# A change to a kernel

A Trainium2 kernel in Tile. Each change is traced through the code before it is run; then its result is given, and at the end why.

## The inputs

From the reference program:

~~~python
D_MODEL = 1024
BATCH = 1
SEQ = 256
DEPTH = 1
CHUNK = 64
GLA_HEADS = 4
GLA_DK = 64
GLA_DV = 128
GLA_GATE_RANK = 16
GLA_TAU = 16.0
ATT_HEADS = 8
ATT_DH = 64
IDX_HEADS = 8
IDX_DH = 32
TOPK_MAX = 256
Q_BLOCK = CHUNK
REL_BUCKETS = 32
REL_MAX_DIST = 128
N_GROUPS = 4
EXPERTS_PER_GROUP = 8
N_EXPERTS = N_GROUPS * EXPERTS_PER_GROUP
EXPERT_TOPK = 2
D_EXPERT = 128
EPS = 1e-6
GLA_QK_W = GLA_HEADS * GLA_DK
GLA_V_W = GLA_HEADS * GLA_DV
ATT_W = ATT_HEADS * ATT_DH
IDX_Q_W = IDX_HEADS * IDX_DH
SPLITS = (GLA_QK_W, GLA_QK_W, GLA_V_W, GLA_V_W, GLA_GATE_RANK, ATT_W, ATT_W, ATT_W, IDX_Q_W, IDX_DH, IDX_HEADS, D_MODEL, D_MODEL)
D_IN = 2 * GLA_QK_W + 2 * GLA_V_W + GLA_GATE_RANK + 3 * ATT_W + IDX_Q_W + IDX_DH + IDX_HEADS + 2 * D_MODEL
DEPTH_2 = 2
N_A_LAYERS = DEPTH_2 // 2
N_B_LAYERS = DEPTH_2 - N_A_LAYERS
D_FF = 2816
D_RNN = 1344
N_LRU_BLOCKS = 16
LRU_BLOCK = D_RNN // N_LRU_BLOCKS
CONV_WIDTH = 4
LRU_C = 8.0
N_HEADS = 16
HEAD_DIM = 64
Q_BLOCK_2 = 128
def setup_inputs(seed=0):
    out = dict(first_inputs(seed))
    for name, value in second_inputs(seed + 1).items():
        if name != "x":
            out[name + "_2"] = value
    return out
def setup_inputs(seed=0):
    import zlib
    import numpy as np
    out = dict(_drawn_inputs(seed))
    spreads = {}
    factors = {'g_gla': 4.161,
     'g_q': 8.0,
     'g_k': 8.0,
     'b_re': 8.0,
     'rg_b_a_2': 21.656,
     'rg_b_x_2': 8.0,
     'rel_bias': 3.267,
     'b_rg': 6.391,
     'ffn1_post_g_2': 2.727,
     'ffn2_post_g_2': 3.395,
     'kv_norm_g_2': 2.914}
    for name, (base, spread) in spreads.items():
        noise = np.random.default_rng([zlib.crc32(name.encode()), seed]).standard_normal(out[name].shape)
        drawn = base * np.exp(spread * noise) if base else spread * noise
        out[name] = jnp.asarray(drawn.astype(out[name].dtype))
    for name, factor in factors.items():
        out[name] = (out[name] * factor).astype(out[name].dtype)
    return out
~~~

## The kernel

This version passes the check below. Parts that the changes do not touch are left out, as marked.

~~~python
import math
from contextlib import ExitStack
import numpy as np
import concourse.bass as bass
import concourse.tile as tile
from concourse import mybir
F32 = mybir.dt.float32
FR = mybir.dt.float32r
I32 = mybir.dt.int32
ALU = mybir.AluOpType
AF = mybir.ActivationFunctionType
AX = mybir.AxisListType
PSUM = bass.MemoryType.PSUM
D = 1024
T = 256
FF = 2816
NJ = FF // 256
RNN = 1344
RT = 11
RP = RT * 128
BLK = 84
FA = (2, 2)
TAIL = {('ffn1', 0): 4, ('ffn2', 0): 4, ('ffn1', 1): 3, ('ffn2', 1): 4}
EPS = 1e-6
NEG = -1.0e30
FILL = -3.0e38
MARK = -3.3e38
PAIRS = [(m, k) for m in range(RT) for k in range(RT)
# ... lines 29 to 31 left out
SP = np.cumsum([0, 256, 256, 512, 512, 16, 512, 512, 512, 256, 32, 8, 1024, 1024])
(QA, KA, VA, RA, ALR, QB, KB, VB, QI, KI, WI, GA, GB) = [int(v) for v in SP[:-1]]
def _cols(w, c0, n=256):
    return w.reshape(8, 128, -1)[:, :, c0:c0 + n].transpose(1, 0, 2).reshape(128, -1)
def _rows(w, r0, nk):
    return w[r0:r0 + 128 * nk].reshape(nk, 128, -1).transpose(1, 0, 2).reshape(128, -1)
def _rows4(w, c0):
    return w.reshape(4, 128, 1024)[:, :, c0:c0 + 512].transpose(1, 0, 2).reshape(128, -1)
def _bucket():
    rel = np.arange(-255, 257)
    n = np.abs(rel)
    nf = np.maximum(n, 1).astype(np.float32)
    large = 8 + (np.log(nf / np.float32(8)) / np.float32(math.log(16)) * np.float32(8)).astype(np.int32)
    large = np.minimum(large, 15)
    return np.where(rel > 0, 16, 0) + np.where(n < 8, n, large)
def constants():
# ... lines 48 to 61 left out
    ]
    cst = np.ascontiguousarray(np.concatenate([np.asarray(a, np.float32) for a in parts], 1))
    oh = np.ascontiguousarray((np.arange(32)[:, None] == _bucket()[None, :]).astype(np.float32))
    return cst, oh, np.eye(128, dtype=np.float32)
C_ID, C_LT, C_TS, C_TI, C_CI, C_CA, C_AD, C_IO, C_ON, C_W4, C_W8, C_GO = (
    0, 128, 256, 384, 512, 514, 642, 770, 1282, 1410, 1414, 1422)
BG = ['g_mix', 'g_ffn', 'kv_norm_g_2'] + [f'{n}{l}' for l in range(2) for n in (
    'ffn1_pre_g_2', 'ffn1_post_g_2', 'mix_pre_g_2', 'mix_post_g_2', 'ffn2_pre_g_2', 'ffn2_post_g_2')]
def pack(i):
    i = {k: np.asarray(v) for k, v in i.items()}
    w = i['w_in'][0]
    z = lambda *s: np.zeros(s, np.float32)
    ch = []
    for j in range(2):
# ... lines 76 to 79 left out
    ch.append(_cols(misc, 0))
    for c0, n in ((KA, 1), (VA, 2), (QA, 1), (RA, 2), (QB, 2), (KB, 2)):
        for j in range(n):
            ch.append(_cols(w, c0 + 256 * j))
    for nm, c0 in (('w_br_gla', GA), ('w_br_att', GB)):
# ... lines 85 to 95 left out
    def ffn(n, l):
        g, u, d = (i[f'{n}_w_{s}_2'][l] for s in ('gate', 'up', 'down'))
        for j in range(NJ):
            ch.append(_cols(g, 256 * j))
            ch.append(_cols(u, 256 * j))
            if 2 <= j < NJ + 2 - TAIL[n, l]:
                ch.append(_rows(d, 256 * (j - 2), 2))
        for j in range(NJ - TAIL[n, l], NJ):
            ch.append(_rows(d, 256 * j, 2))
# ... lines 105 to 140 left out
    cst, oh, idn = constants()
    def rt(v):
        v = v.reshape(-1, RNN)
        v = np.concatenate([v, z(v.shape[0], RP - RNN)], 1)
        return v.reshape(-1, RT, 128).transpose(2, 0, 1).reshape(128, -1)
    par = np.concatenate([rt(i['rg_conv_w_2'][0]), rt(i['rg_conv_b_2'][0]), rt(i['rg_b_a_2'][0]),
                          rt(i['rg_b_x_2'][0]), rt(i['rg_lambda_2'][0])], 1)
    bg = np.stack([i[n].reshape(-1) if n in i else i[n[:-1]][int(n[-1])] for n in BG])
    bs = np.concatenate([i['b_rg'][0], i['b_re'][0], i['b_fgate_2']])[None]
    out = {
# ... lines 151 to 153 left out
        'gc': np.stack([i['g_gla'][0], np.tile(i['g_q'][0], 2), np.tile(i['g_k'][0], 2)], 1),
# ... lines 155 to 161 left out
def build(tc, A, out, dbg=None, stop=None, lookback=(5, 8, 8)):
    nc = tc.nc
    dbg = dbg or (lambda name, ap: None)
    with ExitStack() as ctx:
        _build(tc, nc, A, out, dbg, stop, lookback, ctx)
def _build(tc, nc, A, out, dbg, stop, wbufs, ctx):
    E = ctx.enter_context
    V, S, G, PE = nc.vector, nc.scalar, nc.gpsimd, nc.tensor
    cp = E(tc.tile_pool(name="cp", bufs=1))
    mm = E(tc.tile_pool(name="mm", bufs=2, space=PSUM))
    wr = E(tc.tile_pool(name="wr", bufs=wbufs[0]))
    wh = E(tc.tile_pool(name="wh", bufs=wbufs[1]))
    wl = E(tc.tile_pool(name="wl", bufs=wbufs[2]))
    sm = E(tc.tile_pool(name="sm", bufs=4))
    tp = E(tc.tile_pool(name="tp", bufs=3))
    gp = E(tc.tile_pool(name="gp", bufs=2))
    xp = E(tc.tile_pool(name="xp", bufs=1))
    dr = E(tc.tile_pool(name="dr", bufs=1, space=bass.MemoryType.DRAM))
    def pm(tag="A"):
        return mm.tile([128, 512], F32, name="ps" + tag)
    def wide(tag):
        return [pm(tag), pm(tag)]
    def half(tag="half"):
        return tp.tile([128, 512], F32, name=tag, bufs={"half": 3, "hA": 4, "hC": 4}[tag])
    def accs2():
        return [[pm("C"), pm("C")], [pm("D"), pm("D")]]
    def bcast_rows(ap, n):
        return bass.AP(tensor=ap.tensor, offset=ap.offset, ap=[[0, 128], [1, n]])
    ci = [0]
    class Chunk:
        def __init__(self, nk, eng="AVAV", pool=None):
# ... lines 193 to 196 left out
            for q in range(2):
                hi = (pool or wh).tile([128, 1024], FR, name="hi")
                lo = (pool or wl).tile([128, 1024], FR, name="lo")
                rq = wr.tile([128, 1024], F32, name="raw")
# ... lines 201 to 205 left out
                (V if eng[2 * q + 1] == "V" else G).tensor_tensor(lo, rq, hi.bitcast(F32), op=ALU.subtract)
                self.t.append(tuple(z.rearrange("p (k n) -> p k n", k=self.per) for z in (hi, lo)))
        def at(self, k, c0, n):
            return tuple(z[:, k % self.per, c0:c0 + n] for z in self.t[k // self.per])
    class Plain:
        def __init__(self, hi, lo):
            self.t = (hi, lo)
        def at(self, k, c0, n):
            return tuple(z[:, k, c0:c0 + n] for z in self.t)
    def split(hi, lo, src):
        S.copy(hi, src)
        V.tensor_tensor(lo, src, hi.bitcast(F32), op=ALU.subtract)
    def mm3(o, a, b, first, last):
        PE.matmul(o, a[0], b[0], start=first, stop=False)
        PE.matmul(o, a[0], b[1], start=False, stop=False)
        PE.matmul(o, a[1], b[0], start=False, stop=last)
    def mmf(o, a, b, first=True, last=True):
        PE.matmul(o, a, b, start=first, stop=last)
    def turn(o, a, eye):
        if eye is idt:
            PE.transpose(o, a, idt)
        else:
            mmf(o, a, eye)
    def ix(w, *s):
        return tuple(q[s] for q in w)
    h = cp.tile([128, 2, D], F32, name="h")
    xr = A['x'].rearrange("(a p) d -> p a d", p=128)
    idt = cp.tile([128, 128], F32, name="idt")
    nc.sync.dma_start(h[:, 0], xr[:, 0])
    cst = cp.tile([128, A['cst'].shape[1]], F32, name="cst")
    mhalf = cp.tile([128, 8], F32, name="mhalf")
    V.memset(mhalf, -0.5)
    S.activation(sm.tile([128, 8], F32, name="m8"), mhalf, AF.Square)
    flip = cst[:, C_ID:C_ID + 128]
    ones = cst[:, C_ON:C_ON + 128]
    def gain(name):
        t = gp.tile([128, D], F32, name="g")
        nc.sync.dma_start(t, bcast_rows(A['bg'][BG.index(name):BG.index(name) + 1], D))
        return t
    def rsq(y, v, n):
        G.tensor_tensor(y, v, mhalf[:, 0:n], op=ALU.pow)
    def rstd(parts, mul=1.0, meanwhile=lambda j: None):
        ss = sm.tile([128, 2], F32, name="ss")
        v = sm.tile([128, 1], F32, name="v")
        y = sm.tile([128, 1], F32, name="y")
        for j, p_ in enumerate(parts):
            junk = tp.tile([128, 512], F32, name="junk", bufs=1)
# ... lines 253 to 260 left out
    def transpose_split(src, dst, tt, k0, ptag="B"):
        p = pm(ptag)
        p4 = p.rearrange("p (k t) -> p k t", k=4)
        for k in range(4):
            PE.transpose(p4[:, k], src[:, k * 128:k * 128 + 128], idt)
        s = (slice(None), slice(k0, k0 + 4), slice(tt * 128, tt * 128 + 128))
        split(dst[0][s], dst[1][s], p4)
    def hnorm(tt):
        return rstd([h[:, tt, 0:512], h[:, tt, 512:1024]])
    def pre_a(tt, gb, r=None):
        parts = []
        for hf in range(2):
            s = slice(hf * 512, hf * 512 + 512)
            o = half()
            V.tensor_tensor(o, h[:, tt, s], gb[:, s], op=ALU.mult)
            parts.append(o)
        r = r or hnorm(tt)
        V.tensor_scalar(parts[0], parts[0], r, None, op0=ALU.mult)
        S.activation(parts[1], parts[1], AF.Copy, scale=r)
        return parts, r
    def pre_b(tt, parts, dst, ptag="B"):
        for hf in range(2):
            transpose_split(parts[hf], dst, tt, hf * 4, ptag)
    def pre(tt, gb, dst):
        pre_b(tt, pre_a(tt, gb)[0], dst)
    def newx(n="x"):
        return xp.tile([128, 8, T], FR, name=n + "h"), xp.tile([128, 8, T], FR, name=n + "l")
    def ws(o, W, c0, x, nk=8):
        for k in range(nk):
            mm3(o, W.at(k, c0, 128), ix(x, slice(None), k), k == 0, k == nk - 1)
    def ts(o, x, tt, W, c0, n, nk=8):
        for k0 in range(0, nk, 4):
            for a, b in ((0, 0), (0, 1), (1, 0)):
                for k in range(k0, k0 + 4):
                    mmf(o, x[a][:, k, tt * 128:tt * 128 + 128], W.at(k, c0, n)[b], a + b + k == 0,
                        a == 1 and k == nk - 1)
    def kchunk(eng="AVAV"):
        return Chunk(8, eng)
    def attend_a(qT_, kT_, g4, qt, bias, op, add=None):
        nk = 128 * (qt + 1)
        ps = [pm("A").rearrange("p (a k) -> p a k", a=2) for _ in range(2)]
        for a in range(2):
            for pq in range(2):
                r0 = 64 * pq
                mmf(ps[pq][:, a, 0:nk], qT_[r0:r0 + 64, g4 * 2 + a, qt * 128:qt * 128 + 128],
                    kT_[r0:r0 + 64, g4 * 2 + a, 0:nk])
        out = []
        for pq in range(2):
            lg = half(("hA", "hC")[pq]).rearrange("p (a k) -> p a k", a=2)[:, :, 0:nk]
            mx = sm.tile([128, 2], F32, name="mx2")
            sr = sm.tile([128, 2], F32, name="sr2")
            for a in range(2):
                V.tensor_tensor_reduce(out=lg[:, a], in0=ps[pq][:, a, 0:nk], in1=bias(pq, a), scale=1.0, scalar=FILL,
                                       op0=op, op1=ALU.max, accum_out=mx[:, a:a + 1])
            if add is None:
                V.tensor_scalar(mx, mx, -1.0, None, op0=ALU.mult)
            else:
                V.tensor_tensor(mx, mx, add(pq), op=ALU.add)
                V.scalar_tensor_tensor(mx, mx, -1.0, add(pq), op0=ALU.mult, op1=ALU.add)
            for a in range(2):
                S.activation(lg[:, a], lg[:, a], AF.Exp, bias=mx[:, a:a + 1], accum_out=sr[:, a:a + 1])
            V.reciprocal(sr, sr)
            for a in range(2):
# ... lines 324 to 326 left out
    def attend_b(lgs, v, g4, qt, out_split, eye, tag="C"):
        nk = 128 * (qt + 1)
        po_ = pm(tag)
        PT = []
        for pq in range(2):
            p = pm("B")
            for kt in range(qt + 1):
                for j in range(2):
                    turn(p[:, (kt * 2 + j) * 128:(kt * 2 + j) * 128 + 128], lgs[pq][:, j, kt * 128:kt * 128 + 128], eye)
            t = half(("hA", "hC")[pq])
            S.copy(t[:, 0:2 * nk], p[:, 0:2 * nk])
            PT.append(t)
        for a in range(2):
            for kt in range(qt + 1):
                for pq in range(2):
                    hh = g4 * 4 + 2 * a + pq
                    r0 = 64 * pq
                    mmf(po_[r0:r0 + 64, a * 128:a * 128 + 128], v[:, kt, hh * 64:hh * 64 + 64],
                        PT[pq][:, (kt * 2 + a) * 128:(kt * 2 + a) * 128 + 128], kt == 0, kt == qt)
        s = (slice(None), slice(g4 * 2, g4 * 2 + 2), slice(qt * 128, qt * 128 + 128))
        split(out_split[0][s], out_split[1][s], po_[:, 0:256].rearrange("p (a q) -> p a q", a=2))
    par = cp.tile([128, A['par'].shape[1]], F32, name="par")
    bs = cp.tile([128, 52], F32, name="bs")
    wrt = cp.tile([128, 8, 36], F32, name="wrt")
    wfh = cp.tile([128, 8, 16], FR, name="wfh")
    wfl = cp.tile([128, 8, 16], FR, name="wfl")
    gb = gain('g_mix')
    nc.sync.dma_start(idt, A['idn'])
    X = newx()
    pre(0, gb, X)
    def late_params():
        nc.scalar.dma_start(wrt.rearrange("p k n -> p (k n)"), A['wr'])
        nc.scalar.dma_start(par, A['par'])
        t = half()[:, 0:128]
        nc.scalar.dma_start(t, A['wf'])
        split(wfh, wfl, t.rearrange("p (k n) -> p k n", k=8))
    with ExitStack() as fctx:
        FE = fctx.enter_context
        fb = FE(tc.tile_pool(name="fb", bufs=1))
        ft = FE(tc.tile_pool(name="ft", bufs=2))
        sb_ = FE(tc.tile_pool(name="sb", bufs=1))
        prod = sb_.tile([128, 8, T], F32, name="prod")
        vb = gp.tile([128, D], F32, name="g").rearrange("p (a n) -> p a n", a=2)
        lctx = ExitStack()
        lb = lctx.enter_context(tc.tile_pool(name="lb", bufs=1))
        todo, side = [], []
        def fill(n=1, m=0):
            for _ in range(n):
                if todo:
                    todo.pop(0)()
                for _ in range(m):
                    if side:
                        side.pop(0)()
        def add_ts(nj, tag, done):
            W, ps = [], []
            for tt in range(2):
                for j in range(nj):
                    def f(tt=tt, j=j):
                        if tt == 0:
                            W.append(kchunk("AVAP"))
                        if j == 0 and (nj == 2 or tt == 0):
                            ps.append(pm(tag))
                        c0 = (j if nj == 2 else tt) * 256
                        ts(ps[-1][:, c0:c0 + 256], X, tt, W[j], 0, 256)
                        if j == nj - 1:
                            done(tt, ps[-1])
                    todo.append(f)
        def add_ws(tag, done):
            st = []
            for m in range(2):
                def f(m=m):
                    if m == 0:
                        st.extend((kchunk(), pm(tag)))
                    ws(st[1][:, m * T:m * T + T], st[0], m * 128, X)
                    if m == 1:
                        done(st[1])
                todo.append(f)
        add_ts(2, "D", lambda tt, p: S.copy(vb[:, tt], p))
        gc = fb.tile([128, 3], F32, name="gc")
        rel = fb.tile([32, 8], F32, name="rel")
        ohb = half("hA")[0:32]
        wal = lb.tile([32, 256], F32, name="wal")
        fill()
        nc.sync.dma_start(h[:, 1], xr[:, 1])
        fill()
        for t, u in ((cst, A['cst']), (bs, bcast_rows(A['bs'], 52)), (gc, A['gc']), (rel, A['rel']), (ohb, A['oh']),
                     (wal, A['wal'])):
            nc.sync.dma_start(t, u)
        late = [todo.pop(0), todo.pop(0)]
        pre(1, gb, X)
        qi = fb.tile([128, 2, T], F32, name="qi")
        add_ws("A", lambda p: S.copy(qi.rearrange("p m t -> p (m t)"), p))
        fill(2)
        kiT = fb.tile([128, T], F32, name="kiT")
        aw = fb.tile([64, T], F32, name="aw")
        V.memset(aw[0:32], 1.0)
        def misc(p):
            S.copy(kiT, p[:, 0:T])
            S.copy(aw[0:16], p[0:16, T:2 * T])
            S.activation(aw[32:64], p[32:64, T:2 * T], AF.Copy, scale=1.0 / 16.0)
        add_ws("A", misc)
        fill(2)
        V.tensor_scalar(gc[:, 1:2], gc[:, 1:2], 0.125, None, op0=ALU.mult)
        todo.extend(late)
        ka = lb.tile([128, 512], F32, name="ka")
        kaps = []
        add_ts(1, "A", lambda tt, p: kaps.append(p))
        va = gp.tile([128, D], F32, name="g").rearrange("p (a n) -> p a n", a=2)
        add_ts(2, "D", lambda tt, p: S.copy(va[:, tt], p))
        qaT = fb.tile([128, 2, T], F32, name="qaT")
        add_ws("D", lambda p: S.activation(qaT.rearrange("p a t -> p (a t)"), p, AF.Copy, scale=0.125))
        sr = []
        def swish(tt, p):
            th = half("hC")
            S.activation(th, p, AF.Tanh, scale=0.5)
            V.scalar_tensor_tensor(th, th, 1.0, p, op0=ALU.add, op1=ALU.mult)
            sr.append(th)
        add_ts(2, "D", swish)
        nrm = {}
        def normed(nm):
            def f(tt, p):
                sq = half("hA")
                S.activation(sq, p, AF.Square)
                s8 = sm.tile([128, 8], F32, name="s8")
                y8 = sm.tile([128, 8], F32, name="y8")
                V.tensor_reduce(s8, sq.rearrange("p (a d) -> p a d", a=8), axis=AX.X, op=ALU.add)
                V.tensor_scalar(s8, s8, 1.0 / 64, EPS, op0=ALU.mult, op1=ALU.add)
                rsq(y8, s8, 8)
                qf = half("hA")
                V.tensor_tensor(qf.rearrange("p (a d) -> p a d", a=8), p.rearrange("p (a d) -> p a d", a=8),
                                y8.rearrange("p (a o) -> p a o", o=1).to_broadcast([128, 8, 64]), op=ALU.mult)
                nrm[nm, tt] = qf
            return f
        add_ts(2, "A", normed("q"))
        add_ts(2, "A", normed("k"))
        def add_gates(get):
            for j in range(4):
                add_ws("D", lambda p, j=j: S.activation(
                    get()[:, 2 * j:2 * j + 2].rearrange("p a t -> p (a t)"), p, AF.Tanh, scale=0.5))
        def add_branch(src, done):
            WB = []
            for j in range(2):
                for m2 in range(2):
                    def f(j=j, m2=m2):
                        if m2 == 0:
                            WB.append(Chunk(4))
                        p = pm("D")
                        for m in range(2):
                            ws(p[:, m * T:m * T + T], WB[j], (m2 * 2 + m) * 128, src, nk=4)
                        done(slice(j * 4 + m2 * 2, j * 4 + m2 * 2 + 2), p)
                    todo.append(f)
        def flat(t, s):
            return t[:, s].rearrange("p a t -> p (a t)")
        yT = (fb.tile([128, 4, T], FR, name="yh"), fb.tile([128, 4, T], FR, name="yl"))
        add_gates(lambda: prod)
        add_branch(yT, lambda s, p: V.scalar_tensor_tensor(flat(prod, s), flat(prod, s), 1.0, p, op0=ALU.add,
                                                           op1=ALU.mult))
        pz = pm("C")
        for tt in range(2):
            mmf(pz[:, tt * 256:tt * 256 + 256], aw[0:32, tt * 128:tt * 128 + 128], wal)
        e = half("hC")
        ls = half("hC")
        S.activation(e, pz, AF.Abs)
        S.activation(e, e, AF.Exp, scale=-1.0)
        S.activation(e, e, AF.Ln, bias=ones[:, 0:1])
        V.scalar_tensor_tensor(ls, pz, 0.0, e, op0=ALU.min, op1=ALU.subtract)
        fill()
        wiT = []
        for tt in range(2):
            p = pm("B")
            PE.transpose(p[:, 0:32], aw[32:64, tt * 128:tt * 128 + 128], idt[32:64, 32:64])
            w_ = fb.tile([128, 8], F32, name=f"wi{tt}")
            V.tensor_copy(w_, p[:, 0:8])
            wiT.append(w_)
        d1 = dr.tile([8, 512], F32, name="d1")
        p = pm("B")
        mmf(p[0:8], rel, ohb)
        bv = half("hA")[0:8]
        S.copy(bv, p[0:8])
        nc.gpsimd.dma_start(d1, bv)
        mb, mneg = [], []
        for qt in range(2):
            nk = 128 * (qt + 1)
            sc = ft.tile([128, 256], F32, name="q", bufs=4)[:, 0:nk]
            for hp in range(4):
                p = pm("AB"[hp % 2]).rearrange("p (a k) -> p a k", a=2)
                for a in range(2):
                    hh = hp + 4 * a
                    r0 = 32 * hp
                    mmf(p[:, a, 0:nk], qi[r0:r0 + 32, hh // 4, qt * 128:qt * 128 + 128], kiT[r0:r0 + 32, 0:nk])
                rl = half("hA").rearrange("p (a k) -> p a k", a=2)
                S.activation(rl[:, :, 0:nk], p[:, :, 0:nk], AF.Relu)
                for a in range(2):
                    hh = hp + 4 * a
                    if hh == 0:
                        V.tensor_scalar(sc, rl[:, a, 0:nk], wiT[qt][:, 0:1], None, op0=ALU.mult)
                    else:
                        V.scalar_tensor_tensor(sc, rl[:, a, 0:nk], wiT[qt][:, hh:hh + 1], sc, op0=ALU.mult, op1=ALU.add)
                if hp % 2:
                    fill()
            V.tensor_tensor(sc[:, nk - 128:nk], sc[:, nk - 128:nk], cst[:, C_AD:C_AD + 128], op=ALU.add)
            dbg(f'sc{qt}', sc)
            m_ = ft.tile([128, 256], F32, name="q", bufs=4)[:, 0:nk]
            def top(sc=sc):
                m8 = sm.tile([128, 8], F32, name="m8")
                V.max(out=m8, in_=sc)
                V.match_replace(out=sc, in_to_replace=m8, in_values=sc, imm_value=MARK)
            side.extend([top] * 8)
            side.append(lambda sc=sc, m_=m_: V.tensor_scalar(m_, sc, -3.2e38, NEG, op0=ALU.is_gt, op1=ALU.mult))
            mneg.append(m_)
        dec = lb.tile([128, 2, 4], F32, name="dec")
        ps, pd = pm("C"), pm("B")
        for tt in range(2):
            mmf(ps[:, tt * 256:tt * 256 + 256], cst[:, C_LT:C_LT + 128], ls[:, tt * 256:tt * 256 + 256])
            for hp in range(2):
                mmf(pd[:, hp * 4 + tt * 2:hp * 4 + tt * 2 + 2], ls[:, tt * 256 + hp * 128:tt * 256 + hp * 128 + 128],
                    cst[:, C_CI:C_CI + 2])
        e2 = half("hC")
        S.activation(e2, ps, AF.Exp, scale=1.0 / 16)
        S.activation(dec.rearrange("p a c -> p (a c)"), pd[:, 0:8], AF.Exp, scale=1.0 / 16)
        V.tensor_tensor(ka, kaps[0], e2, op=ALU.mult)
        fill(4, 2)
        St = []
        for c2 in range(2):
            p = pm("A")
            for c in range(2 * c2, 2 * c2 + 2):
                r0 = 64 * (c % 2)
                q = p[:, (c % 2) * 256:(c % 2) * 256 + 256]
                for hh in range(4):
                    mmf(q[64 * (hh % 2):64 * (hh % 2) + 64, (hh // 2) * 128:(hh // 2) * 128 + 128],
                        ka[r0:r0 + 64, c2 * 256 + hh * 64:c2 * 256 + hh * 64 + 64],
                        va[r0:r0 + 64, c2, hh * 128:hh * 128 + 128])
                St.append(lb.tile([128, 2, 128], F32, name="St", bufs=4))
                for hp in range(2):
                    if c == 0:
                        V.tensor_copy(St[c][:, hp], q[:, hp * 128:hp * 128 + 128])
                    else:
                        V.scalar_tensor_tensor(St[c][:, hp], St[c - 1][:, hp], dec[:, hp, c:c + 1],
                                               q[:, hp * 128:hp * 128 + 128], op0=ALU.mult, op1=ALU.add)
        fill(6, 2)
        pe = [pm("C"), pm("C")]
        for c in range(4):
            for pq in range(2):
                for a in range(2):
                    mmf(pe[pq][64 * (c % 2):64 * (c % 2) + 64, (c // 2) * 256 + a * 128:(c // 2) * 256 + a * 128 + 128],
                        qaT[64 * pq:64 * pq + 64, a, c * 64:c * 64 + 64], St[c][64 * pq:64 * pq + 64, a])
        of = []
        for pq in range(2):
            s4 = sm.tile([128, 4], F32, name="s4")
            y4 = sm.tile([128, 4], F32, name="y4")
            sq = half("hC")
            S.activation(sq, pe[pq], AF.Square)
            V.tensor_reduce(s4, sq.rearrange("p (a d) -> p a d", a=4), axis=AX.X, op=ALU.add)
# ... lines 580 to 587 left out
            of.append(sq)
        fill(2, 2)
        for tt in range(2):
            p = pm("C")
# ... lines 592 to 595 left out
            s = (slice(None), slice(0, 4), slice(tt * 128, tt * 128 + 128))
            S.activation(yT[0][s], p4, AF.Copy, scale=gc[:, 0:1])
            V.scalar_tensor_tensor(yT[1][s], p4, gc[:, 0:1], yT[0][s].bitcast(F32), op0=ALU.mult, op1=ALU.subtract)
        lctx.close()
        gbt = FE(tc.tile_pool(name="sg", bufs=1)).tile([128, 8, T], F32, name="gbt")
        add_gates(lambda: gbt)
        while side:
            side.pop(0)()
        for qt in range(2):
            nk = 128 * (qt + 1)
            p = pm("B")
            mmf(p[:, 0:nk], flip, mneg[qt])
            m_ = fb.tile([128, nk], F32, name=f"mb{qt}")
            S.copy(m_, p[:, 0:nk])
            mb.append(m_)
        qT, kT = [fb.tile([128, 4, T], F32, name=nm + "T") for nm in "qk"]
        def spin(nm, tt):
            qf = nrm[nm, tt]
            p2 = pm("B")
            for k in range(4):
                turn(p2[:, k * 128:k * 128 + 128], qf[:, k * 128:k * 128 + 128], flip if nm == "q" else idt)
            S.activation((qT if nm == "q" else kT)[:, :, tt * 128:tt * 128 + 128], p2.rearrange("p (k t) -> p k t", k=4),
                         AF.Copy, scale=gc[:, 1:2] if nm == "q" else gc[:, 2:3])
        atT = (fb.tile([128, 4, T], FR, name="ath"), fb.tile([128, 4, T], FR, name="atl"))
        order = ((0, 0), (0, 1), (1, 0), (1, 1))
        lgs = {}
        def biases(qt, g4):
            nk = 128 * (qt + 1)
            bts = []
            for pq in range(2):
                bt = ft.tile([128, 2, 256], F32, name="bt")[:, :, 0:nk]
                nc.gpsimd.dma_start(bt, bass.AP(tensor=d1.tensor, offset=d1.offset + 128 - 128 * qt + 512 * (g4 * 4 + pq),
                                                ap=[[1, 128], [1024, 2], [1, nk]]))
                G.tensor_tensor(bt, bt, mb[qt].rearrange("p (o k) -> p o k", o=1).to_broadcast([128, 2, nk]),
                                op=ALU.add)
                bts.append(bt)
            return bts
        def at_a(i):
            bts = biases(*order[i])
            lgs[i] = attend_a(qT, kT, order[i][1], order[i][0], lambda pq, a: bts[pq][:, a], ALU.add)
        def at_b(i):
            attend_b(lgs[i], vb, order[i][1], order[i][0], atT, flip)
# ... lines 638 to 650 left out
        def mixed(s, p):
            t, x0, x1 = flat(gbt, s), flat(mx[0], s), flat(mx[1], s)
            V.scalar_tensor_tensor(t, t, 1.0, p, op0=ALU.add, op1=ALU.mult)
            V.tensor_tensor(t, t, flat(prod, s), op=ALU.add)
            S.activation(x0, t, AF.Copy, scale=0.5)
            V.scalar_tensor_tensor(x1, t, 0.5, x0.bitcast(F32), op0=ALU.mult, op1=ALU.subtract)
# ... lines 657 to 660 left out
    bh = cp.tile([128, 22], F32, name="bh")
    nsp = cp.tile([128, 2, 11], F32, name="nsp")
    with ExitStack() as mctx:
        ME = mctx.enter_context
        mp = ME(tc.tile_pool(name="mp", bufs=1))
        mt = ME(tc.tile_pool(name="mt", bufs=2))
        gb = gain('g_ffn')
        xs = (mp.tile([128, 2, D], FR, name="xsh"), mp.tile([128, 2, D], FR, name="xsl"))
        oh = mp.tile([128, 2, 4], F32, name="oh")
        wi = mp.tile([128, 2, 8], F32, name="wi")
        po = accs2()
        WO = [Chunk(2) for _ in range(4)]
        def w_out(tt, k0, k1):
            for nh in range(2):
                for k in range(k0, k1):
                    mm3(po[tt][nh], ix(mx, slice(None), k, slice(tt * 128, tt * 128 + 128)),
                        WO[k // 2].at(k % 2, nh * 512, 512), k == 0, k == 7)
                if k1 == 8:
                    s = slice(nh * 512, nh * 512 + 512)
                    V.tensor_tensor(h[:, tt, s], po[tt][nh], h[:, tt, s], op=ALU.add)
        def first_max(v, n, w0, o, mval):
            q = mt.tile([128, 8], F32, name="fq")
            qm = sm.tile([128, 1], F32, name="fm")
            V.tensor_reduce(mval, v, axis=AX.X, op=ALU.max)
            V.scalar_tensor_tensor(q[:, 0:n], v, mval, cst[:, w0:w0 + n], op0=ALU.is_equal, op1=ALU.mult)
            V.tensor_reduce(qm, q[:, 0:n], axis=AX.X, op=ALU.max)
            V.tensor_scalar(o, q[:, 0:n], qm, None, op0=ALU.is_equal)
        def col(nm):
            return sm.tile([128, 1], F32, name=nm)
        def route(tt):
# ... lines 691 to 707 left out
            L = mt.tile([128, 36], F32, name="L")
# ... lines 709 to 717 left out
        def weigh(tt, L, gm):
# ... lines 719 to 721 left out
            ex = mt.tile([128, 4], F32, name="ex")
            S.activation(ex, L[:, 0:4], AF.Exp, bias=ng, accum_out=gs)
            el = mt.tile([128, 8], F32, name="el")
# ... lines 725 to 727 left out
            o1 = mt.tile([128, 8], F32, name="o1")
            o2 = mt.tile([128, 8], F32, name="o2")
# ... lines 730 to 743 left out
        r0 = route(0)
# ... lines 745 to 747 left out
        for tt in range(2):
            dbg(f'h1_{tt}', h[:, tt])
        dbg('oh', oh)
        rk = mp.tile([128, 2], F32, name="rk")
        for tt in range(2):
# ... lines 753 to 757 left out
            t4 = mt.tile([128, 4], F32, name="t4")
            V.tensor_tensor(t4, p[:, 0:4], oh[:, tt], op=ALU.mult)
            V.tensor_reduce(rk[:, tt:tt + 1], t4, axis=AX.X, op=ALU.add)
        def choose(g0, first_slot):
            r_ = rk
            if first_slot:
                r_ = mt.tile([128, 2], F32, name="rk2")
                V.tensor_scalar(r_, rk, -float(first_slot), None, op0=ALU.add)
            sel = mt.tile([128, 2, 256], FR, name="sel")
            for tt in range(2):
                V.tensor_scalar(sel[:, tt], cst[:, C_IO + g0 * 128:C_IO + g0 * 128 + 256], r_[:, tt:tt + 1], None,
                                op0=ALU.is_equal)
            return sel, [tuple(mt.tile([128, 8, 128], FR, name=n, bufs=3) for n in ("xgh", "xgl")) for _ in range(2)]
        def gather(sel, xg, part):
            p = pm("B")
            for k in range(2):
                for tt in range(2):
                    for q in range(2):
                        k0 = (part * 2 + k) * 128
                        mmf(p[:, k * 256:k * 256 + 256], xs[q][:, tt, k0:k0 + 128], sel[:, tt], tt + q == 0, tt + q == 2)
            s = slice(part * 2, part * 2 + 2)
            for g in range(2):
                split(xg[g][0][:, s], xg[g][1][:, s], p.rearrange("p (k g s) -> p g k s", k=2, g=2)[:, g])
        def weights_of(sel, g):
            cb = mt.tile([128, 8], F32, name="cb")
            p = pm("B")
            for tt in range(2):
                mmf(p[:, 0:8], sel[:, tt, g * 128:g * 128 + 128].bitcast(F32), wi[:, tt], tt == 0, tt == 1)
            V.tensor_copy(cb, p[:, 0:8])
            return cb
        def slots_of(sel, g):
            sT = mt.tile([128, 2, 128], FR, name="sT")
            p = pm("B")
            for tt in range(2):
                PE.transpose(p[:, tt * 128:tt * 128 + 128], sel[:, tt, g * 128:g * 128 + 128].bitcast(F32), idt)
            S.copy(sT, p[:, 0:256].rearrange("p (a t) -> p a t", a=2))
            return sT
        def gate(p, cb, e):
            t = mt.tile([128, 128], F32, name="sgm")
            S.activation(t, p[:, 0:128], AF.Silu)
            V.scalar_tensor_tensor(t, t, cb[:, e:e + 1], p[:, 128:256], op0=ALU.mult, op1=ALU.mult)
            return t
        def turned_split(t):
            p = pm("B")
            PE.transpose(p[:, 0:128], t, idt)
            hd = (mt.tile([128, 128], FR, name="hdh"), mt.tile([128, 128], FR, name="hdl"))
            split(hd[0], hd[1], p[:, 0:128])
            return hd
        def halves(ya):
            yg = [tuple(half(n).bitcast(FR) for n in ("hA", "hC")) for _ in range(2)]
            for nh in range(2):
                split(*yg[nh], ya[nh])
            return yg
        def scatter(yg, sT, tt, nh):
            s = slice(nh * 512, nh * 512 + 512)
            p = pm("B")
            for q in range(2):
                mmf(p, sT[:, tt], yg[nh][q], q == 0, q == 1)
            V.tensor_tensor(h[:, tt, s], p, h[:, tt, s], op=ALU.add)
# ... lines 817 to 821 left out
        for tt in range(2):
            mmf(p[:, 0:4], ones, oh[:, tt], tt == 0, tt == 1)
        nmax = mp.tile([128, 1], F32, name="nmax")
        nint = mp.tile([128, 1], I32, name="nint")
# ... lines 826 to 829 left out
        e = mp.tile([128, 11], F32, name="le")
        s_ = mp.tile([128, 11], F32, name="ls")
        s2 = mp.tile([128, 11], F32, name="ls2")
        po = mp.tile([128, 11], F32, name="lpo")
        S.activation(e, lam, AF.Abs)
        S.activation(e, e, AF.Exp, scale=-1.0)
        V.tensor_scalar(s_, e, 2.0, None, op0=ALU.add)
        V.reciprocal(s_, s_)
        V.tensor_tensor(s_, s_, e, op=ALU.mult)
        V.tensor_tensor(s2, s_, s_, op=ALU.mult)
# ... lines 840 to 843 left out
        V.scalar_tensor_tensor(po, s_, 2.0, po, op0=ALU.mult, op1=ALU.mult)
        V.tensor_scalar(e, lam, -1.0, 0.0, op0=ALU.mult, op1=ALU.max)
        V.tensor_tensor(po, po, e, op=ALU.add)
        V.tensor_scalar(nsp[:, 0], po, -4.0, None, op0=ALU.mult)
        V.tensor_scalar(nsp[:, 1], po, 2.0, None, op0=ALU.mult)
        c0 = ci[0]
        later = {}
        prev = None
        DW = None
        def finish(ya, e, hd, DW):
            for nh in range(2):
                mm3(ya[nh], hd, DW.at(e % 2, nh * 512, 512), e == 0, e == 7)
        for g in range(4):
# ... lines 857 to 861 left out
            for e in range(8):
                GU = Chunk(8, "AVAP")
                if e % 2 == 0:
                    DW = Chunk(2, "AVAP")
# ... lines 866 to 883 left out
                def put(i, ya=ya, sT=sT, yg=[]):
                    if not yg:
                        yg.extend(halves(ya))
                    scatter(yg, sT, i // 2, i % 2)
# ... lines 888 to 893 left out
        def quarter_chunk(c, q):
            raw = half()
            nc.sync.dma_start(raw, A['ws'][c][:, q * 512:q * 512 + 512])
            w = tuple(half(n).bitcast(FR) for n in ("hA", "hC"))
            split(*w, raw)
            return w
# ... lines 900 to 923 left out
    for tt in range(2):
# ... lines 925 to 927 left out
    def postnorm(accs, tt, gq, scaled):
        t = []
        def gained(hf):
            t.append(half())
            V.tensor_tensor(t[hf], accs[hf], gq[:, hf * 512:hf * 512 + 512], op=ALU.mult)
        r = rstd(accs, 4.0 if scaled else 1.0, gained)
        for hf in range(2):
            s = slice(hf * 512, hf * 512 + 512)
            V.scalar_tensor_tensor(h[:, tt, s], t[hf], r, h[:, tt, s], op0=ALU.mult, op1=ALU.add)
    pend = []
    def flush():
        while pend:
            pend.pop()()
    def begin(gb, X, one, two, r=(None, None)):
        p0, r0 = pre_a(0, gb, r[0])
        pre_b(0, p0, X)
        flush()
        one()
        p1, r1 = pre_a(1, gb, r[1])
        two()
        pre_b(1, p1, X)
        return r0, r1
    def ts_a(Ws, X, tt, scale=1.0, tag="A"):
        p = pm(tag)
        for q in range(2):
            ts(p[:, q * 256:q * 256 + 256], X, tt, Ws[q], 0, 256)
        t = half("hA")
        S.activation(t, p, AF.Copy, scale=scale)
        return t
    def ts_b(t, tt, dst):
        p = pm("B")
        for k in range(4):
            PE.transpose(p[:, k * 128:k * 128 + 128], t[:, k * 128:k * 128 + 128], idt)
        dst(tt, p)
    def turned(gb, X, put, eng="AVAV", scale=1.0):
        Ws = [[], []]
        t = {}
        def a(c, tt, tag="A"):
            if not Ws[c]:
                Ws[c].extend([kchunk(eng), kchunk(eng)])
            t[c, tt] = ts_a(Ws[c], X, tt, scale, tag)
        def b(c, tt):
            ts_b(t[c, tt], tt, lambda tt, p: put(c, tt, p))
        begin(gb, X, lambda: a(0, 0), lambda: a(1, 0))
        b(0, 0)
        return a, b
    def down_pair(accs, tt, hid, DW, first, last):
        for f, nh in (((0, 0), (1, 0), (0, 1), (1, 1)) if last else ((0, 0), (0, 1), (1, 0), (1, 1))):
            mm3(accs[tt][nh], ix(hid, slice(None), f, slice(tt * 128, tt * 128 + 128)),
                DW.at(f, nh * 512, 512), first and f == 0, last and f == 1)
    def ffn(n, l, r=(None, None), nd=4):
        with ExitStack() as c2:
            hp = c2.enter_context(tc.tile_pool(name="hp", bufs=2))
            wd = c2.enter_context(tc.tile_pool(name="wd", bufs=nd or 1))
            gb, gq = gain(f'{n}_pre_g_2{l}'), gain(f'{n}_post_g_2{l}')
            X = newx()
# ... lines 984 to 987 left out
            def dn(j, tts=(0, 1)):
                if dw[j] is None:
                    dw[j] = Chunk(2, pool=wd if nd and j < NJ - 2 else None)
                for tt in tts:
                    down_pair(accs, tt, hid[j], dw[j], j == 0, j == NJ - 1)
            def newhid(j):
                hid[j] = (hp.tile([128, 2, T], FR, name="hh", bufs=4), hp.tile([128, 2, T], FR, name="hl", bufs=4))
            def gu_a(j, tt):
                if gu[j] is None:
                    gu[j] = (kchunk(), kchunk())
                    newhid(j)
                p = pm()
                for q in range(2):
                    ts(p[:, q * 256:q * 256 + 256], X, tt, gu[j][q], 0, 256)
                t = hp.tile([128, 256], F32, name="hs")
                S.activation(t, p[:, 0:256], AF.Silu)
                V.tensor_tensor(t, t, p[:, 256:512], op=ALU.mult)
                hs[j, tt] = t
            def gu_b(j, tt):
                p = pm("B")
                for f in range(2):
                    PE.transpose(p[:, f * 128:f * 128 + 128], hs[j, tt][:, f * 128:f * 128 + 128], idt)
                s = (slice(None), slice(None), slice(tt * 128, tt * 128 + 128))
                split(hid[j][0][s], hid[j][1][s], p[:, 0:256].rearrange("p (f t) -> p f t", f=2))
            def gu_ws(j):
# ... lines 1013 to 1022 left out
                t = hp.tile([128, 512], F32, name="hs")
# ... lines 1024 to 1044 left out
        nj = (nt + 1) // 2
        Ws = [None] * nj
        def part(j, tt):
            if Ws[j] is None:
                Ws[j] = Chunk(2)
            for f in range(2):
                k = 2 * j + f
                if k >= nt:
                    continue
                for nh in range(2):
                    mm3(accs[tt][nh], xT(k, slice(tt * 128, tt * 128 + 128)),
                        Ws[j].at(f, nh * 512, 512), k == 0, k == nt - 1)
# ... lines 1057 to 1059 left out
        for tt in range(2):
# ... lines 1061 to 1064 left out
    def lru(l):
        with ExitStack() as c2:
# ... lines 1067 to 1069 left out
            X = newx()
            lt = c2.enter_context(tc.tile_pool(name="lt", bufs=50))
            def tile_(dt=F32):
                return lt.tile([128, T], dt, name="t")
            rec, rs, ge, aa, th, sq = ([None] * RT for _ in range(6))
            cur = [None, -1]
            def intile(i):
                if cur[1] != i // 2:
                    cur[0], cur[1] = kchunk("AVAP" if i < RT else "VVVP"), i // 2
                return cur[0], (i % 2) * 128
            raw = [tile_() for _ in range(8)]
            def put(c, tt, p):
                for f in range(4):
                    (S.copy if f % 2 else V.tensor_copy)(raw[4 * c + f][:, tt * 128:tt * 128 + 128],
                                                         p[:, f * 128:f * 128 + 128])
# ... lines 1085 to 1107 left out
            def gate_in(m):
                j = (m + 1) // 2
                if m % 2 or m == 0:
                    banks[j] = pm("CDCDAB"[j])
                W, c0 = intile(RT + m)
                ws(banks[j][:, (m + 1) % 2 * T:(m + 1) % 2 * T + T], W, c0, X)
# ... lines 1114 to 1138 left out
            def after(a, b):
                tc.add_manual_dep(b.ins, a.ins.name,
                                  mybir.DependencyInfo(mybir.DependencyClass.NoSync, mybir.DependencyReason.DATA),
                                  reason="one activation table at a time")
# ... lines 1143 to 1176 left out
    with ExitStack() as actx:
        kp = actx.enter_context(tc.tile_pool(name="kp", bufs=1))
        K_ = kp.tile([128, 8, T], F32, name="K")
        Vv = kp.tile([128, 2, D], F32, name="Vv")
        bf = kp.tile([16, 1], F32, name="bf")
        nc.scalar.dma_start(bf, bass.AP(tensor=A['bs'].tensor, offset=A['bs'].offset + 36, ap=[[1, 16], [1, 1]]))
        cq = kp.tile([128, 2, 16], F32, name="cq")
        cT = kp.tile([16, T], F32, name="cT")
        d3 = dr.tile([16, T], F32, name="d3")
        xk = ExitStack()
        xkp = xk.enter_context(tc.tile_pool(name="xk", bufs=1))
        gb = gain('kv_norm_g_2')
        X = (xkp.tile([128, 8, T], FR, name="kxh"), xkp.tile([128, 8, T], FR, name="kxl"))
        def vproj(c, tt):
            if not Ws[c]:
                Ws[c].extend([kchunk(), kchunk()])
            p = pm("AB"[c])
            for q in range(2):
                ts(p[:, q * 256:q * 256 + 256], X, tt, Ws[c][q], 0, 256)
            S.copy(Vv[:, tt, c * 512:c * 512 + 512], p)
# ... lines 1197 to 1199 left out
        for r_ in rk_:
            t = kp.tile([128, 1], F32, name=f"rkv{len(rkv)}")
# ... lines 1202 to 1209 left out
        z = kp.tile([16, T], F32, name="fz")
        e = kp.tile([16, T], F32, name="fe")
        S.activation(e, p, AF.Abs, bias=bf)
        S.activation(e, e, AF.Exp, scale=-1.0)
        S.activation(e, e, AF.Ln, bias=ones[0:16, 0:1])
        V.tensor_scalar(z, p, bf, 0.0, op0=ALU.add, op1=ALU.min)
        V.tensor_tensor(e, z, e, op=ALU.subtract)
        V.memset(z, 1.0)
        V.tensor_tensor_scan(cT, z, e, 0.0, op0=ALU.mult, op1=ALU.add)
        nc.gpsimd.dma_start(d3, cT)
        p = pm()
        for tt in range(2):
            PE.transpose(p[:, tt * 16:tt * 16 + 16], cT[:, tt * 128:tt * 128 + 128], idt[0:16, 0:16])
        V.tensor_copy(cq.rearrange("p a b -> p (a b)"), p[:, 0:32])
        for j in range(4):
            W = kchunk()
# ... lines 1226 to 1231 left out
        with ExitStack() as c2:
            ap_ = c2.enter_context(tc.tile_pool(name="ap", bufs=1))
            at = c2.enter_context(tc.tile_pool(name="at", bufs=2))
            gb, gq = gain('mix_pre_g_21'), gain('mix_post_g_21')
            X = newx()
            qT = ap_.tile([128, 8, T], F32, name="aq")
            def put(c, tt, p):
                S.copy(qT[:, 4 * c:4 * c + 4, tt * 128:tt * 128 + 128], p.rearrange("p (k t) -> p k t", k=4))
            ta, tb = turned(gb, X, put, scale=0.125)
            tb(1, 0)
            oT = (ap_.tile([128, 8, T], FR, name="oh"), ap_.tile([128, 8, T], FR, name="ol"))
            cm = cst[:, C_CA:C_CA + 128].rearrange("p (o k) -> p o k", o=1).to_broadcast([128, 4, 128])
            accs = accs2()
            WO = [None] * 4
            def heads(hg, qt):
                nk = 128 * (qt + 1)
                ck = at.tile([128, 4, nk], F32, name=f"ck{qt}")
                nc.gpsimd.dma_start(ck, bass.AP(tensor=d3.tensor, offset=d3.offset + hg * 4 * T,
                                                ap=[[0, 128], [T, 4], [1, nk]]))
                G.tensor_tensor(ck[:, :, nk - 128:nk], ck[:, :, nk - 128:nk], cm, op=ALU.add)
                def c_of(pq):
                    return cq[:, qt, hg * 4 + pq:hg * 4 + 4:2]
                lgs = attend_a(qT, K_, hg, qt, lambda pq, a: ck[:, a * 2 + pq], ALU.subtract, c_of)
                return lgs, Vv, hg, qt, oT, idt, "D"
            def w_o(j, tt):
                if WO[j] is None:
                    WO[j] = Chunk(2)
                for f in range(2):
                    k = 2 * j + f
                    for nh in range(2):
                        mm3(accs[tt][nh], ix(oT, slice(None), k, slice(tt * 128, tt * 128 + 128)),
                            WO[j].at(f, nh * 512, 512), k == 0, k == 7)
# ... lines 1264 to 1285 left out
    for tt in range(2):
        nc.sync.dma_start(orr[:, tt], h[:, tt])
def kernel(**inputs):
    import concourse.bacc as bacc
    from concourse.bass_utils import run_bass_kernel_spmd
    arrays = {f"in_{k}_dram": v for k, v in pack(inputs).items()}
    nc = bacc.Bacc("TRN2", target_bir_lowering=False, num_devices=1)
    A = {k[3:-5]: nc.dram_tensor(k, v.shape, mybir.dt.from_np(v.dtype), kind="ExternalInput").ap()
         for k, v in arrays.items()}
    out = nc.dram_tensor("out_0_dram", (T, D), F32, kind="ExternalOutput").ap()
    with tile.TileContext(nc) as tc:
        build(tc, A, out)
    r = run_bass_kernel_spmd(nc, [arrays], core_ids=[0])
    return r.results[0]["out_0_dram"].reshape(1, T, D)
~~~

## The check

Each version is built for the chip and then run in the instruction-level simulator with its race detector on. The run must end, and the outputs must be finite and agree with the reference within bounds. A version can fail by a data race, a semaphore race, a deadlock, NaN or inf, wrong values, a read of memory that it has not written, or a refusal by the build. The simulator fills memory that was never written with NaN and refuses most reads of bytes that still belong to an earlier tile. Tile gives a tile its slot at its first write; tiles of one tag take their slots in the order in which the code first writes them, while other ready work may be reordered; a deadlock over slots is found when the kernel is built.

## Change 1, to the kernel above

~~~diff
--- before.py
+++ after.py
@@ -20,6 +20,7 @@
 RP = RT * 128
 BLK = 84
 FA = (2, 2)
+FB = (3, 0, 1, 0)
 TAIL = {('ffn1', 0): 4, ('ffn2', 0): 4, ('ffn1', 1): 3, ('ffn2', 1): 4}
 EPS = 1e-6
 NEG = -1.0e30
@@ -355,10 +356,10 @@
     X = newx()
     pre(0, gb, X)
     def late_params():
-        nc.scalar.dma_start(wrt.rearrange("p k n -> p (k n)"), A['wr'])
-        nc.scalar.dma_start(par, A['par'])
+        nc.sync.dma_start(wrt.rearrange("p k n -> p (k n)"), A['wr'])
+        nc.sync.dma_start(par, A['par'])
         t = half()[:, 0:128]
-        nc.scalar.dma_start(t, A['wf'])
+        nc.sync.dma_start(t, A['wf'])
         split(wfh, wfl, t.rearrange("p (k n) -> p k n", k=8))
     with ExitStack() as fctx:
         FE = fctx.enter_context
@@ -377,13 +378,13 @@
                 for _ in range(m):
                     if side:
                         side.pop(0)()
-        def add_ts(nj, tag, done):
+        def add_ts(nj, tag, done, eng="AVAP"):
             W, ps = [], []
             for tt in range(2):
                 for j in range(nj):
                     def f(tt=tt, j=j):
                         if tt == 0:
-                            W.append(kchunk("AVAP"))
+                            W.append(kchunk(eng))
                         if j == 0 and (nj == 2 or tt == 0):
                             ps.append(pm(tag))
                         c0 = (j if nj == 2 else tt) * 256
@@ -401,7 +402,7 @@
                     if m == 1:
                         done(st[1])
                 todo.append(f)
-        add_ts(2, "D", lambda tt, p: S.copy(vb[:, tt], p))
+        add_ts(2, "D", lambda tt, p: S.copy(vb[:, tt], p), "AVAV")
         gc = fb.tile([128, 3], F32, name="gc")
         rel = fb.tile([32, 8], F32, name="rel")
         ohb = half("hA")[0:32]
@@ -504,6 +505,18 @@
         bv = half("hA")[0:8]
         S.copy(bv, p[0:8])
         nc.gpsimd.dma_start(d1, bv)
+        fill(FB[0])
+        dec = lb.tile([128, 2, 4], F32, name="dec")
+        ps, pd = pm("C"), pm("B")
+        for tt in range(2):
+            mmf(ps[:, tt * 256:tt * 256 + 256], cst[:, C_LT:C_LT + 128], ls[:, tt * 256:tt * 256 + 256])
+            for hp in range(2):
+                mmf(pd[:, hp * 4 + tt * 2:hp * 4 + tt * 2 + 2], ls[:, tt * 256 + hp * 128:tt * 256 + hp * 128 + 128],
+                    cst[:, C_CI:C_CI + 2])
+        e2 = half("hC")
+        S.activation(e2, ps, AF.Exp, scale=1.0 / 16)
+        S.activation(dec.rearrange("p a c -> p (a c)"), pd[:, 0:8], AF.Exp, scale=1.0 / 16)
+        V.tensor_tensor(ka, kaps[0], e2, op=ALU.mult)
         mb, mneg = [], []
         for qt in range(2):
             nk = 128 * (qt + 1)
@@ -522,30 +535,19 @@
                         V.tensor_scalar(sc, rl[:, a, 0:nk], wiT[qt][:, 0:1], None, op0=ALU.mult)
                     else:
                         V.scalar_tensor_tensor(sc, rl[:, a, 0:nk], wiT[qt][:, hh:hh + 1], sc, op0=ALU.mult, op1=ALU.add)
-                if hp % 2:
-                    fill()
+                fill(FB[1 + hp % 2])
             V.tensor_tensor(sc[:, nk - 128:nk], sc[:, nk - 128:nk], cst[:, C_AD:C_AD + 128], op=ALU.add)
             dbg(f'sc{qt}', sc)
             m_ = ft.tile([128, 256], F32, name="q", bufs=4)[:, 0:nk]
             def top(sc=sc):
                 m8 = sm.tile([128, 8], F32, name="m8")
-                V.max(out=m8, in_=sc)
+                with tc.issue_after(anchor.ins):
+                    V.max(out=m8, in_=sc)
                 V.match_replace(out=sc, in_to_replace=m8, in_values=sc, imm_value=MARK)
             side.extend([top] * 8)
             side.append(lambda sc=sc, m_=m_: V.tensor_scalar(m_, sc, -3.2e38, NEG, op0=ALU.is_gt, op1=ALU.mult))
             mneg.append(m_)
-        dec = lb.tile([128, 2, 4], F32, name="dec")
-        ps, pd = pm("C"), pm("B")
-        for tt in range(2):
-            mmf(ps[:, tt * 256:tt * 256 + 256], cst[:, C_LT:C_LT + 128], ls[:, tt * 256:tt * 256 + 256])
-            for hp in range(2):
-                mmf(pd[:, hp * 4 + tt * 2:hp * 4 + tt * 2 + 2], ls[:, tt * 256 + hp * 128:tt * 256 + hp * 128 + 128],
-                    cst[:, C_CI:C_CI + 2])
-        e2 = half("hC")
-        S.activation(e2, ps, AF.Exp, scale=1.0 / 16)
-        S.activation(dec.rearrange("p a c -> p (a c)"), pd[:, 0:8], AF.Exp, scale=1.0 / 16)
-        V.tensor_tensor(ka, kaps[0], e2, op=ALU.mult)
-        fill(4, 2)
+        fill(FB[3])
         St = []
         for c2 in range(2):
             p = pm("A")
@@ -556,10 +558,12 @@
                     mmf(q[64 * (hh % 2):64 * (hh % 2) + 64, (hh // 2) * 128:(hh // 2) * 128 + 128],
                         ka[r0:r0 + 64, c2 * 256 + hh * 64:c2 * 256 + hh * 64 + 64],
                         va[r0:r0 + 64, c2, hh * 128:hh * 128 + 128])
+            for c in range(2 * c2, 2 * c2 + 2):
+                q = p[:, (c % 2) * 256:(c % 2) * 256 + 256]
                 St.append(lb.tile([128, 2, 128], F32, name="St", bufs=4))
                 for hp in range(2):
                     if c == 0:
-                        V.tensor_copy(St[c][:, hp], q[:, hp * 128:hp * 128 + 128])
+                        anchor = V.tensor_copy(St[c][:, hp], q[:, hp * 128:hp * 128 + 128])
                     else:
                         V.scalar_tensor_tensor(St[c][:, hp], St[c - 1][:, hp], dec[:, hp, c:c + 1],
                                                q[:, hp * 128:hp * 128 + 128], op0=ALU.mult, op1=ALU.add)
~~~

### Trace

1. The hunks, in order.
- New constant `FB = (3, 0, 1, 0)`.
- `late_params`: three DMAs (`wrt`, `par`, a "half" tile) move from the scalar queue to the sync queue.
- `add_ts` gains `eng`, default "AVAP".
- The `vb` projection passes "AVAV".
- `fill(FB[0])` is new, and the decay block (`dec`, `ps` tag C, `pd` tag B, `e2` tag hC, `ka`, `kaps[0]`) moves ahead of the score loop.
- The score loop calls `fill(FB[1 + hp % 2])`; `V.max` is issued after `anchor`; `fill(4, 2)` becomes `fill(FB[3])`.
- The `St` loop is split: all matmuls of a `c2` into `p` (tag A) come first, the VectorE reads after; `anchor` names the `c == 0` copy.

2. DMA queue and engine string. The three DMAs are plain F32 copies with no cast, legal from SP. The call of `late_params` is left out, so its place among the weight loads cannot be traced. With "AVAV", `eng[1]` and `eng[3]` are "V", so `tensor_tensor(lo, rq, hi.bitcast(F32))` runs on VectorE on SBUF tiles that start at partition 0. The lines using `eng[0]` and `eng[2]` are left out; both letters stay "A".

3. The `todo` queue from `todo.extend(late)` on: items 1-2 `vb` for tt=1, 3-4 the `ka` projection, 5-8 `va`, 9-10 `qaT`, 11-14 `swish`, 15-18 normed q, 19-22 normed k. Pops after the change:
- `fill()` after `ls`: item 1.
- `fill(3)`: items 2, 3, 4.
- Score loop: even `hp` gives `FB[1] = 0`, odd `hp` gives `FB[2] = 1`; two pops per `qt`, items 5-8.
- `fill(FB[3])`: none.
- `fill(6, 2)`: items 9-14. `fill(2, 2)`: items 15-16.

4. Is each moved read preceded by its writer? `kaps[0]`: item 3 allocates the bank, writes columns 0:256 and appends it; item 4 writes 256:512 of the same `ps[-1]`. Both precede `V.tensor_tensor(ka, kaps[0], e2)`. `ls` is written before the first `fill()`. `va[:, 0]` is copied at item 6 and `va[:, 1]` at item 8, the pop at qt=1, hp=3, ahead of the `St` matmuls. `qaT` is written at item 10, inside `fill(6, 2)`, ahead of the `pe` matmuls. `sr` has both entries at item 14, the last pop of that same call. Every printed reader finds its data.

5. The pop total. The old code had popped 1 + 4 + 4 + 6 + 2 = 17 items after `fill(2, 2)`; the new has 1 + 3 + 4 + 0 + 6 + 2 = 16. `nrm["k", 1]` appears at item 22. The lines that call `spin` and the later fills (638 to 650) are left out, so the effect of one fewer pop cannot be settled. It remains an open risk that would surface at trace time.

6. Slots. Tag A (2 banks): the `ka` bank is released by the `ka` multiply, which needs only `e2`, so hp=0 and hp=2 rotate freely. Tag C: `pz` and `ps` make 2, and `pz` is last read by the op that writes `ls`. Tag B: two `wiT` banks, the `rel` bank, then `pd`, which the `dec` activation frees before hp=3 needs it. Tag hC (4): `e`, `ls`, `e2`, the first two dead once `ps` and `pd` are formed; then two `th` and two `sq`, in the same order as before. No holder waits on a later allocation.

7. `anchor`. `fill` pops `side` only when `m > 0`, and the calls with `FB` leave `m = 0`. The first `top` runs in `fill(6, 2)`, after the assignment, and the name lives in the scope of `_build`, which `top` closes over. `side` holds 18 items: 12, then 4, then 2 in `while side`, all before `mneg` is read. Can the edge close a cycle? The anchor copy needs `ka`, `va` and a tag-A bank; none of these depends on `V.max`, `m8` or `m_`. The edge only delays the top-k chain.

8. The split `St` loop, c2=0, one bank `p`. The stationary and moving operands start at partition `r0 = 64 * (c % 2)`, and that start partition is the row tile.
- c=0, rows 0:64: hh=0 writes partitions 0:64, columns 0:128; hh=1 64:128, 0:128; hh=2 0:64, 128:256; hh=3 64:128, 128:256.
- c=1, rows 64:128: the same partition ranges, columns 256:512.
For c2=1, c=2 and c=3 repeat this in the other A bank. Values are safe from the written-bits: each `mmf` has start and stop set, so it overwrites, and a clear touches bits, not data.

9. What ordered the two row tiles before? The old loop placed `V.tensor_copy(St[0][:, hp], q[...])` between the c=0 and c=1 matmuls. Tile serializes same-bank accesses of two engines within a tensor, so the copy waited for the c=0 matmuls to finish and the c=1 matmuls waited for the copy. The split removes both waits from that place; for c2=1 the `scalar_tensor_tensor` of c=2 did the same job and has moved as well.

10. What orders them now? The eight matmuls stand back to back on TensorE. The c=1 operands come from the same writers as those of c=0 (one multiply for `ka`, one copy for `va[:, c2]`), so they bring no new wait. Tile gives two TensorE instructions queue order only. The Trainium skill, page "TensorE: Matmul & The Clock Gate", states that matmuls start and end in program order but that matmuls on different row groups run concurrently, starting a few nanoseconds apart. So c=1, hh=0 (partitions 0:64) can overlap c=0, hh=2, and c=1, hh=1 (partitions 64:128) can overlap c=0, hh=3. The Trainium skill, page "PSUM — Partial Sum Buffer", states that different row tiles may not access one bank at the same time, that software must synchronize them, that disjoint columns of a bank × quadrant still collide, and that such writes raise the collision error at four or more fp32 columns. These write 128 columns each. No printed line separates them: this is a PSUM bank conflict between two unordered TensorE writes.

11. Neighbouring matmuls. In the score loop each bank `p` takes one `r0 = 32 * hp`. `pe[pq]` gives each row tile its own bank. The moved `ps` and `pd` matmuls use all 128 rows. The later VectorE reads of `p` are cross-engine and ordered by Tile. The `St` banks are the only place where the change lets two row tiles share a bank.

12. Weighing. The data flow, slots and `anchor` edge hold by steps 4, 6 and 7. The shortfall of one pop could stop the trace, but its deciding lines are left out and it is only possible. The missing order in step 10 is present on every schedule, in both `c2` trips, first at the c=1 matmuls of c2=0. The forecast is a failure by a data race on that PSUM bank, with some chance that the detector accepts queue order there or that the builder objects first.

Verdict before the run: it fails with a data race (chance of passing: 20 in 100).

### Result

The version failed with a data race.

~~~text
PsumBankConflict: PSUM bank conflict (core 0): PE WRITE(psA_730) and the earlier PE WRITE(psA_730) both use PSUM bank 4, partitions 0-31, and nothing orders them: the earlier instruction is PE instruction #382 and engine PE is only synchronized with PE instructions through #325. PSUM collision: two Tensor Engine matmuls from different row tiles (stationary operands at SBUF partitions 0 and 64, tiling mode 64x64) write the same PSUM bank quadrant (partitions 0-63 and 0-63) without ordering. The PE array runs different row tiles of one tiling mode concurrently; on trn2 this is NRT error 1004 (PSUM_COLLISION) at 4 or more fp32 columns per matmul and silently wrong sums at 1-2 columns.
Prior Instruction I-733 :  PE Matmult out=[dt.float32@psA_730_set+128:[[512, 64], [1, 128]]] in=[dt.float32@g_393_set+256:[[1024, 64], [1, 128]], dt.float32@ka_392_set+128:[[512, 64], [1, 64]]] start_tensor_calc=True stop_tensor_calc=True tile_size=(64, 64) tile_position=(0, 0) 
Current Instruction I-735 :  PE Matmult out=[dt.float32@psA_730_set+256:[[512, 64], [1, 128]]] in=[dt.float32@g_393_set+65536:[[1024, 64], [1, 128]], dt.float32@ka_392_set+32768:[[512, 64], [1, 64]]] start_tensor_calc=True stop_tensor_calc=True tile_size=(64, 64) tile_position=(64, 0) 
~~~

## Trying a fix

Step 10 found it. I-733 (`psA_730_set+128`, `tile_position=(0, 0)`) is its c=0, hh=2 matmul and I-735 (+256, position (64, 0)) its c=1, hh=0. Each row tile needs its own A bank; that cures both `c2` trips and keeps the matmuls ahead of the reads.

~~~diff
--- before.py
+++ after.py
@@ -550,9 +550,9 @@
         fill(FB[3])
         St = []
+        pa = [pm("A"), pm("A")]
         for c2 in range(2):
-            p = pm("A")
             for c in range(2 * c2, 2 * c2 + 2):
                 r0 = 64 * (c % 2)
-                q = p[:, (c % 2) * 256:(c % 2) * 256 + 256]
+                q = pa[c % 2][:, c2 * 256:c2 * 256 + 256]
                 for hh in range(4):
                     mmf(q[64 * (hh % 2):64 * (hh % 2) + 64, (hh // 2) * 128:(hh // 2) * 128 + 128],
@@ -560,5 +560,5 @@
                         va[r0:r0 + 64, c2, hh * 128:hh * 128 + 128])
             for c in range(2 * c2, 2 * c2 + 2):
-                q = p[:, (c % 2) * 256:(c % 2) * 256 + 256]
+                q = pa[c % 2][:, c2 * 256:c2 * 256 + 256]
                 St.append(lb.tile([128, 2, 128], F32, name="St", bufs=4))
                 for hp in range(2):
~~~

Bank `pa[0]` takes only operands from partition 0 and `pa[1]` only those from partition 64. The four 256-column blocks fill the two A banks without overlap. Tag A still allocates two tiles here and no fill intervenes, so no slot cycle appears. The `c2` = 1 matmuls wait for reads of `c2` = 0, which need nothing later. The build had already passed the trace. A later fault hidden by this one is the remaining risk, and it is small. Chance of passing: 88 in 100.

The patched version passed the check.

The run confirms that no two row tiles now conflict in the `St` banks; the patched version was not run on a chip. The patch cures the fault and keeps the split loop. It gives up an overlap: the failing version wrote `c2` = 1 into the other A bank, whereas those matmuls now wait for the `c2` = 0 reads of their own bank. The printed code shows no other place to mend.

## Why change 1 failed

The rule comes from the Trainium skill, page "PSUM — Partial Sum Buffer": different row tiles may not access one bank at once, and software must synchronize them. Before the change, the VectorE reads of `q` between the two groups protected them, since Tile ordered those reads against both. A chip would be harmed too: that page reports error 1004 from four fp32 columns per matmul, and these write 128 (not run).

The trace in hindsight. Step 10 decided it, building on steps 8 and 9. The counts hold on recount: 17 pops before, 16 after, 18 `side` items. Steps 2 and 5 rested on left-out lines (the `late_params` call, the uses of `eng[0]` and `eng[2]`, the later fills). The patched version alters only the `St` loop and so keeps the 16 pops, the sync-queue DMAs and the `anchor` edge; together they pass the check. The result also settles the doubt of step 12: the build accepted the kernel, and the detector did not accept queue order between row tiles.

To carry over. When a change moves VectorE or ScalarE reads out from between matmuls that write one PSUM tile, check the start partition of each matmul's operands. If two row tiles of one tiling mode now write the same bank and quadrant with no wait or explicit drain between them, disjoint columns do not make it safe.
